# A change to a kernel

A Trainium2 kernel in Tile. Each change is traced through the code before it is run; then its result is given, and at the end why.

## The inputs

From the reference program:

~~~python
D_MODEL = 1024
BATCH = 1
SEQ = 512
DEPTH = 2
GRID_W = 64
CTX_LEN = 256
EPS = 1e-6
NA_HEADS = 8
NA_HEAD_DIM = 64
NA_WIDTH = NA_HEADS * NA_HEAD_DIM
NA_WIN_R = 8
NA_WIN_C = 16
NA_QBLOCK_C = 16
NA_KBAND_C = NA_QBLOCK_C + NA_WIN_C
POOL_WINDOWS = (2, 4, 8, 16)
POOL_GROUP = 128
POOL_WIDTH = POOL_GROUP * len(POOL_WINDOWS)
MLA_HEADS = 8
MLA_NOPE = 64
MLA_ROPE = 32
MLA_V = 64
MLA_Q_RANK = 512
MLA_KV_RANK = 256
MLA_QBLOCK = 128
ROPE_BASE = 10000.0
N_BRANCH = 3
BRANCH_W = 512
D_FF = 2816
CONV_W = 3
IN_SIZES = (NA_WIDTH, NA_WIDTH, NA_WIDTH, POOL_WIDTH, MLA_Q_RANK, MLA_KV_RANK, MLA_ROPE, N_BRANCH * D_MODEL)
IN_COLS = 3 * NA_WIDTH + POOL_WIDTH + MLA_Q_RANK + MLA_KV_RANK + MLA_ROPE + N_BRANCH * D_MODEL
kernel_name = 'hybrid_dit_na_pool_mla_block'
_drawn_inputs = setup_inputs
def setup_inputs(seed: int = 0) -> dict:
    key = jax.random.key(seed)
    ks = jax.random.split(key, 24)
    f32 = jnp.float32
    def nrm(k, shape, s):
        return jax.random.normal(k, shape, f32) * s
    def gain(k, n):
        return 1.0 + 0.05 * jax.random.normal(k, (DEPTH, n), f32)
    return {
        'x': nrm(ks[0], (BATCH, SEQ, D_MODEL), 1.0),
        'c': nrm(ks[1], (BATCH, D_MODEL), 1.0),
        'ctx': nrm(ks[2], (BATCH, CTX_LEN, D_MODEL), 1.0),
        'c_ctx': nrm(ks[3], (D_MODEL,), 1.0),
        'w_ada': nrm(ks[4], (DEPTH, D_MODEL, 6 * D_MODEL), 0.5 * D_MODEL ** -0.5),
        'b_ada': nrm(ks[5], (DEPTH, 6 * D_MODEL), 0.02),
        'norm_pre1': gain(ks[6], D_MODEL),
        'norm_post1': gain(ks[7], D_MODEL),
        'norm_pre2': gain(ks[8], D_MODEL),
        'norm_post2': gain(ks[9], D_MODEL),
        'w_in': nrm(ks[10], (DEPTH, D_MODEL, IN_COLS), D_MODEL ** -0.5),
        'na_rpb': nrm(ks[11], (DEPTH, NA_HEADS, 2 * NA_WIN_R - 1, 2 * NA_WIN_C - 1), 0.1),
        'pool_w': nrm(ks[12], (DEPTH, len(POOL_WINDOWS), POOL_GROUP, POOL_GROUP), POOL_GROUP ** -0.5),
        'pool_scale': 1.0 + 0.1 * jax.random.normal(ks[13], (DEPTH, POOL_WIDTH), f32),
        'mla_q_norm': gain(ks[14], MLA_Q_RANK),
        'w_uq': nrm(ks[15], (DEPTH, MLA_Q_RANK, MLA_HEADS * (MLA_NOPE + MLA_ROPE)), MLA_Q_RANK ** -0.5),
        'mla_kv_norm': gain(ks[16], MLA_KV_RANK),
        'w_ukv': nrm(ks[17], (DEPTH, MLA_KV_RANK, MLA_HEADS * (MLA_NOPE + MLA_V)), MLA_KV_RANK ** -0.5),
        'w_branch': nrm(ks[18], (DEPTH, N_BRANCH, BRANCH_W, D_MODEL), BRANCH_W ** -0.5),
        'w_o': nrm(ks[19], (DEPTH, D_MODEL, D_MODEL), D_MODEL ** -0.5),
        'w_up': nrm(ks[20], (DEPTH, D_MODEL, 2 * D_FF), D_MODEL ** -0.5),
        'conv_w': nrm(ks[21], (DEPTH, CONV_W, 2 * D_FF), CONV_W ** -0.5),
        'conv_b': nrm(ks[22], (DEPTH, 2 * D_FF), 0.02),
        'w_down': nrm(ks[23], (DEPTH, D_FF, D_MODEL), D_FF ** -0.5),
    }
def setup_inputs(seed=0):
    import zlib
    import numpy as np
    out = dict(_drawn_inputs(seed))
    spreads = {}
    factors = {'norm_post1': 2.743,
     'norm_post2': 2.789,
     'na_rpb': 8.0,
     'mla_q_norm': 8.0,
     'mla_kv_norm': 8.0,
     'conv_b': 5.55}
    for name, (base, spread) in spreads.items():
        noise = np.random.default_rng([zlib.crc32(name.encode()), seed]).standard_normal(out[name].shape)
        drawn = base * np.exp(spread * noise) if base else spread * noise
        out[name] = jnp.asarray(drawn.astype(out[name].dtype))
    for name, factor in factors.items():
        out[name] = (out[name] * factor).astype(out[name].dtype)
    return out
~~~

## The kernel

This version passes the check below. Parts that the changes do not touch are left out, as marked.

~~~python
import math
from contextlib import ExitStack
import concourse.bass as bass
import concourse.tile as tile
from concourse import mybir
from concourse.masks import make_identity
F32 = mybir.dt.float32
F32R = mybir.dt.float32r
AF = mybir.ActivationFunctionType
ALU = mybir.AluOpType
AX = mybir.AxisListType
PSUM = bass.MemoryType.PSUM
DRAM = bass.MemoryType.DRAM
D = 1024
KD = 8
SX = 512
SC = 256
NL = 2
EPS = 1e-6
FF = 2816
NFT = FF // 128
NEG = -1.0e30
HP = 100
BC = 704
PACE0, PACE1 = 12000.0, 6000.0
POOL_NORM = ()
# ... lines 27 to 33 stand in the diff
NWIN = 47
BIAS_OF_BLOCK = (0, 1, 1, 2)
BAND0 = (0, 8, 24, 32)
class Need:
    def __init__(self, reads=(), takes=(), at=0.0):
        self.reads, self.takes, self.at = reads, takes, at
class Sched:
    HOP = 230.0
    SLACK = 1500.0
    def __init__(self):
        self.t = 0.0
        self.ready, self.last, self.slots, self.slot_of = {}, {}, {}, {}
        self.busy = {}
        self.npool, self.by = 0, {}
        self.back, self.end = None, 0.0
    def pool(self, pool, bufs):
        return _Pool(self, pool, bufs)
    def took(self, key, bufs, name):
        sl = self.slots.setdefault(key, [])
        war = 0.0
        if len(sl) >= bufs:
            old = min(sl, key=lambda x: self.last.get(x, 0.0))
            sl.remove(old)
            war = self.last.get(old, 0.0)
        sl.append(name)
        self.ready[name] = self.last[name] = war
    def free_at(self, key, bufs):
        sl = self.slots.get(key, [])
        return 0.0 if len(sl) < bufs else min(self.last.get(x, 0.0) for x in sl) + self.HOP
    def put(self, eng, start, dur):
        q = self.busy.setdefault(eng, [])
        while len(q) > 40:
            q.pop(0)
        lo = q[0][0] if q else 0.0
        start = max(start, lo)
        for n, (a, b) in enumerate(q):
            if start + dur <= a:
                q.insert(n, (start, start + dur))
                return start + dur
            start = max(start, b)
        q.append((start, start + dur))
        return start + dur
    def op(self, eng, dur, outs, ins, late=0.0):
        t = 0.0
        for x in ins + outs:
            if x in self.ready:
                t = max(t, self.ready[x] + (120.0 if self.by.get(x) == eng else 200.0))
        e = self.end = self.put(eng, t, dur)
        for x in ins + outs:
            if x in self.ready:
                self.last[x] = max(self.last[x], e)
        for x in outs:
            if x in self.ready:
                self.ready[x], self.by[x] = e + late, eng
    def pe(self, dur, out, ins):
        for x in ins:
            if x in self.ready:
                self.t = max(self.t, self.ready[x] + self.HOP)
        if out in self.ready:
            self.t = max(self.t, self.ready[out])
        self.t += dur
        for x in ins + [out]:
            if x in self.ready:
                self.last[x] = max(self.last[x], self.t)
        if out in self.ready:
            self.ready[out], self.by[out] = self.t, "T"
    def when(self, w):
        t = w.at
        for x in w.reads:
            t = max(t, self.ready.get(x.name, 0.0) + self.HOP + self.SLACK)
        for p, tag, bufs in w.takes:
            t = max(t, p.free_at(tag, bufs))
        return t
    def step(self, u):
        w = next(u[3])
        u[2] = w if callable(w) or isinstance(w, Need) else self.t + w
    def run(self, gens):
        live = [[p, n, 0.0, g] for n, (p, g) in enumerate(gens)]
        while live:
            best = None
            for u in live + ([self.back] if self.back else []):
                w = u[2]
                if callable(w):
                    if not w():
                        continue
# ... lines 119 to 142 left out
class _Pool:
    def __init__(self, sch, pool, bufs):
        self.sch, self.pool, self.bufs = sch, pool, bufs
        sch.npool += 1
        self.id = sch.npool
    def tile(self, shape, dt, tag=None, bufs=None, name=None):
        kw = {} if bufs is None else {"bufs": bufs}
        t = self.pool.tile(shape, dt, tag=tag or name, name=name, **kw)
        self.sch.took((self.id, tag or name), bufs or self.bufs, t.name)
        return t
    def free_at(self, tag, bufs):
        return self.sch.free_at((self.id, tag), bufs or self.bufs)
class _Eng:
# ... lines 156 to 158 left out
    def __getattr__(self, op):
        f = getattr(self.eng, op)
        def call(*a, **kw):
            r = f(*a, **kw)
            outs, ins, n, psum, ptr = [], [], 0, False, 0
            for k, v in list(enumerate(a)) + list(kw.items()):
                if hasattr(v, "shape") and hasattr(v, "name"):
                    (outs if k in ("out", "accum_out", 0) else ins).append(v.name)
                    m = 1
                    for d in v.shape[1:]:
# ... lines 169 to 172 left out
            if self.key == "D":
                self.sch.op("D", 4.0 * n * kw["out"].shape[0] / DRATE, outs, ins, 2000.0)
# ... lines 175 to 185 left out
class _NC:
    def __init__(self, sch, nc):
        self.vector = _Eng(sch, "V", nc.vector)
        self.scalar = _Eng(sch, "A", nc.scalar)
        self.gpsimd = _Eng(sch, "P", nc.gpsimd)
        self.sync = _Eng(sch, "D", nc.sync)
        self.tensor = nc.tensor
def body(tc, I, out):
    sch = Sched()
    nc = _NC(sch, tc.nc)
    es = ExitStack()
    def mm(out, lhsT, rhs, start, stop):
        n = 1
        for d in rhs.shape[1:]:
            n *= d
        sch.pe(max(n, 256) * 0.4167 + 2.5 if rhs.dtype == F32R else max(n, 16) * 1.667, out.name, [lhsT.name, rhs.name])
        nc.tensor.matmul(out=out, lhsT=lhsT, rhs=rhs, start=start, stop=stop)
    def tr(out, in_):
        sch.pe(109, out.name, [in_.name])
        nc.tensor.transpose(out=out, in_=in_, identity=ident)
    const = es.enter_context(tc.tile_pool(name="const", bufs=1))
    dram = es.enter_context(tc.tile_pool(name="dram", bufs=1, space=DRAM))
    wp = sch.pool(es.enter_context(tc.tile_pool(name="wp", bufs=1)), 1)
    sm = es.enter_context(tc.tile_pool(name="sm", bufs=8))
    ad = es.enter_context(tc.tile_pool(name="ad", bufs=1))
    psum = {}
    pes = [ExitStack()]
    def psum_pools(name, nmm, n1):
        pes[0].close()
        pes[0] = ExitStack()
        psum["mm"] = sch.pool(pes[0].enter_context(tc.tile_pool(name="mm" + name, bufs=nmm, space=PSUM, reuse_waits="tile")), nmm)
        if n1:
            psum["p1"] = sch.pool(pes[0].enter_context(tc.tile_pool(name="p1" + name, bufs=n1, space=PSUM, reuse_waits="tile")), n1)
    class _P:
        def __init__(self, k):
            self.k = k
        def tile(self, *a, **kw):
            return psum[self.k].tile(*a, **kw)
        def free_at(self, tag, bufs):
            return psum[self.k].free_at(tag, bufs)
    pmm, ps1 = _P("mm"), _P("p1")
    MM, P1 = (pmm, "mm", None), (ps1, "p1", None)
    psum_pools("h", 3, 2)
    man = ExitStack()
    man.enter_context(tc.manual_schedule(engines={mybir.EngineType.PE}))
    ident = const.tile([128, 128], F32, name="ident")
    make_identity(tc.nc, ident)
    ones = const.tile([128, 128], F32, name="ones")
    nc.vector.memset(ones, 1.0)
    sel = const.tile([128, 4], F32, name="sel")
    nc.vector.memset(sel, 0.0)
    nc.vector.memset(sel[:, 0:1], 1.0)
    nc.vector.memset(sel[:, 3:4], 1.0)
    mhalf = const.tile([128, 8], F32, name="mhalf")
    nc.vector.memset(mhalf, -0.5)
    rope_c = const.tile([128, 768], F32, name="rope_c")
    xs = [dram.tile([SX, D], F32, name=f"xs{i}") for i in range(3)]
    cs = [dram.tile([SC, D], F32, name=f"cs{i}") for i in range(2)]
    moda = [dram.tile([2, 6 * D], F32, name=f"moda{i}") for i in range(NL)]
    accd = [dram.tile([8, 128, 768], F32, name=f"accd{i}") for i in range(NL)]
    gated = [dram.tile([8, 128, 768], F32, name=f"gated{i}") for i in range(NL)]
    cnt = {"lo": 0}
    def split(src, n, hi, lo, eng=None, scale=None):
        if scale is not None:
            nc.scalar.activation(out=hi, in_=src, func=AF.Copy, scale=scale)
            nc.vector.scalar_tensor_tensor(out=lo, in0=src, scalar=scale, in1=hi.bitcast(F32),
                                           op0=ALU.mult, op1=ALU.subtract)
            return
        nc.scalar.copy(out=hi, in_=src)
        cnt["lo"] += 1
        e = eng or (nc.gpsimd if cnt["lo"] % 3 == 0 else nc.vector)
        e.tensor_sub(out=lo, in0=src, in1=hi.bitcast(F32))
    class W:
        def __init__(self, src, shape, scale=None):
            self.src, self.shape, self.scale = src, shape, scale
            self.raw = self.w = None
            self.n = 1
            for s_ in shape:
                self.n *= s_
        def dma(self):
# ... lines 266 to 277 stand in the diff
                else:
                    r = lambda t: t[:, :n].rearrange("p (a k c) -> p a k c", a=self.shape[0], k=self.shape[1])
                self.w, self.whi, self.wlo = (r(hi), r(lo)), hi, lo
            return self.w
    def dense(tasks):
        ws = []
        for w, _ in tasks:
            if w is not None and w not in ws:
                ws.append(w)
        pos = {id(w): n for n, w in enumerate(ws)}
        def ahead(n):
            for m in range(n, min(n + 2, len(ws))):
                ws[m].dma()
            if n < len(ws):
                ws[n].prep()
        ahead(0)
        seen = set()
        for w, g in tasks:
            if w is not None:
                w.prep()
                if id(w) not in seen:
                    seen.add(id(w))
                    ahead(pos[id(w)] + 1)
                yield Need([w.whi, w.wlo], [MM])
            yield from g(w.w if w is not None else None)
    def parts(T):
        return [(0, SX), (SX, T)] if T > SX else [(0, T)]
    def mm3(ps, w, mov, nk, T):
        (wh, wl), (mh, ml) = w, mov
        n = 0
        for k in range(nk):
            for ww, mv in ((wh, ml), (wh, mh), (wl, mh)):
                for a, b in parts(T):
                    mm(out=ps[:, a:b], lhsT=ww[:, k, :], rhs=mv[:, k, a:b], start=n == 0, stop=n == 3 * nk - 1)
                n += 1
            if k < nk - 1:
                yield 0
    def evac(ps, hi, lo, scale=None):
        if scale is None:
            nc.scalar.copy(out=hi, in_=ps)
            nc.vector.tensor_sub(out=lo, in0=ps, in1=hi.bitcast(F32))
        else:
            nc.scalar.activation(out=hi, in_=ps, func=AF.Copy if isinstance(scale, float) else AF.Identity, scale=scale)
            nc.vector.scalar_tensor_tensor(out=lo, in0=ps, scalar=scale, in1=hi.bitcast(F32),
                                           op0=ALU.mult, op1=ALU.subtract)
    def rstd_of(ss, ss2=None):
        r = sm.tile([128, 1], F32, tag="rstd", name="rstd")
        nc.gpsimd.tensor_scalar(out=r, in0=ss, scalar1=1.0 if ss2 is None else ss2, scalar2=D * EPS,
                                op0=ALU.mult if ss2 is None else ALU.add, op1=ALU.add)
        nc.gpsimd.tensor_tensor(out=r, in0=r, in1=mhalf[:, 0:1], op=ALU.pow)
        return r
    st = const.tile([128, 8, 2], F32, name="st")
    tch = sm.tile([128, 16], F32, tag="tch", bufs=2, name="tch")
    cin = sm.tile([128, 16], F32, tag="cin", bufs=1, name="cin")
    nc.sync.dma_start(out=cin, in_=I["c2"])
    nc.scalar.activation(out=tch, in_=cin, func=AF.Tanh, scale=0.5)
    nc.vector.scalar_tensor_tensor(out=tch, in0=tch, scalar=1.0, in1=cin, op0=ALU.add, op1=ALU.mult)
    nc.vector.tensor_scalar_mul(out=st.rearrange("p k s -> p (k s)"), in0=tch, scalar1=0.5)
    def ada_end(l, ch, ps, ns):
        sec, half = ch // 2, ch % 2
        gain = {1: "norm_pre1", 2: "norm_post1", 4: "norm_pre2", 5: "norm_post2"}.get(sec)
        cols = slice(ch * 512, (ch + 1) * 512)
        bt = ad.tile([2, 512], F32, tag="adab", bufs=1, name="adab")
        nc.sync.dma_start(out=bt, in_=I["b_ada2"][l, :, cols])
        rt = ad.tile([2, 512], F32, tag="adar", bufs=1, name="adar")
        nc.vector.tensor_add(out=rt, in0=ps[0:2, :], in1=bt)
        if gain is not None:
            gt = ad.tile([2, 512], F32, tag="adag", bufs=1, name="adag")
            nc.sync.dma_start(out=gt, in_=I[gain][l, :, half * 512:(half + 1) * 512])
            nc.gpsimd.tensor_scalar(out=gt, in0=gt, scalar1=32.0, scalar2=None, op0=ALU.mult)
            add = 1.0 if sec in (1, 4) else 0.0
            nc.vector.scalar_tensor_tensor(out=rt, in0=rt, scalar=add, in1=gt, op0=ALU.add, op1=ALU.mult)
        nc.sync.dma_start(out=moda[l][0:ns, cols], in_=rt[0:ns])
    def ada_raw(l, ch, q):
        raw = wp.tile([128, 1024], F32, tag="raw", bufs=3, name="rawa")
        nc.sync.dma_start(out=raw, in_=I["w_ada"][l, ch, q])
        return raw
    def ada_back(items, pace):
        for l, ch, ns in items:
            accs = [ad.tile([128, 512], F32, tag="adacc", bufs=2, name="adacc") for _ in range(ns)]
            for q in range(4):
                raw = ada_raw(l, ch, q)
                yield Need([raw])
                for k in (2 * q, 2 * q + 1):
                    w = raw[:, (k % 2) * 512:(k % 2 + 1) * 512]
                    for s in range(ns):
                        sc = st[:, k, s:s + 1]
# ... lines 365 to 372 left out
            for s in range(ns):
                mm(out=ps[0:2, :], lhsT=sel[:, 2 * s:2 * s + 2], rhs=accs[s], start=s == 0, stop=s == ns - 1)
# ... lines 375 to 391 left out
            ps = ps1.tile([128, 512], F32, tag="p1", name="hps")
            for k in range(4):
                tr(ps[:, k * 128:(k + 1) * 128], t[:, (4 * g + k) * 128:(4 * g + k + 1) * 128])
            pv = ps.rearrange("p (k c) -> p k c", k=4)
            evac(pv, hhi[:, 4 * g:4 * g + 4, tt * 128:(tt + 1) * 128], hlo[:, 4 * g:4 * g + 4, tt * 128:(tt + 1) * 128])
    def softmax_tail(P, n, s):
        r = sm.tile([128, 1], F32, tag="rs", name="rs")
        nc.vector.reciprocal(out=r, in_=s)
        nc.vector.tensor_scalar_mul(out=P[:, :n], in0=P[:, :n], scalar1=r)
    def transpose_n(P, n):
        ps = ps1.tile([128, 512], F32, tag="p1", name="tps")
        for i in range(n):
            tr(ps[:, i * 128:(i + 1) * 128], P[:, i * 128:(i + 1) * 128])
        return ps
    def first2(w0, w1, mov, T, dst):
        ws = (w0.prep(), w1.prep())
        for _ in ws:
            dst.append(pmm.tile([128, 1024], F32, tag="mm", name="f2ps"))
        bounds = [(a, a + 256) for a in range(0, T, 256)]
        n = [0, 0]
        for a, b in bounds:
            tts = range(a // 128, b // 128)
            yield lambda: all(t in tokens for t in tts)
            yield Need(at=max(tokens[t] for t in tts) + sch.HOP)
            for q in range(2):
                (wh, wl), (mh, ml) = ws[q], mov
                c = 0
                for k in range(8):
                    for ww, mv in ((wh, ml), (wh, mh), (wl, mh)):
                        mm(out=dst[q][:, a:b], lhsT=ww[:, k, :], rhs=mv[:, k, a:b], start=c == 0, stop=c == 23)
                        c += 1
                yield 0
    tokens = {}
    def token_chain(g, tt):
        yield from g
        tokens[tt] = sch.end
    SIDES = ("left", "right")
    hes = ExitStack()
    hp = hes.enter_context(tc.tile_pool(name="hp0", bufs=1, side="left", reuse_waits="tile"))
    hhi = hp.tile([128, KD, 768], F32R, tag="hhi", name="hhi")
    hlo = hp.tile([128, KD, 768], F32R, tag="hlo", name="hlo")
    f2 = []
    with tc.tile_pool(name="pre0", bufs=1, side="right", reuse_waits="tile") as pre:
        pre = sch.pool(pre, 1)
        sel34 = pre.tile([34, 2], F32, name="sel34")
        nc.vector.memset(sel34, 0.0)
        nc.vector.tensor_copy(out=sel34[0:2], in_=ident[0:2, 0:2])
        nc.vector.tensor_copy(out=sel34[32:34], in_=ident[32:34, 32:34])
        st34 = pre.tile([128, 8, 34], F32R, name="st34")
        nc.gpsimd.memset(st34.bitcast(F32), 0.0)
        nc.vector.tensor_copy(out=st34[:, :, 0:2], in_=st)
        nc.vector.tensor_sub(out=st34[:, :, 32:34], in0=st, in1=st34[:, :, 0:2].bitcast(F32))
        adac = pre.tile([128, 3, 8], F32, name="adac")
        nc.sync.dma_start(out=adac, in_=I["ada_c"])
        nc.vector.tensor_scalar(out=adac[:, 0], in0=adac[:, 0], scalar1=32.0, scalar2=None, op0=ALU.mult)
        nc.vector.tensor_scalar(out=adac[:, 1], in0=adac[:, 1], scalar1=1.0, scalar2=None, op0=ALU.add)
        NRAW = 5
        xnt = pre.tile([128, KD, 768], F32, tag="xnt", name="xnt")
        raws, xin = {}, {}
        def raw_load(n):
            if n < 16:
                raws[n] = pre.tile([128, 1024], F32, tag="raw0", bufs=NRAW, name="raw0")
                nc.sync.dma_start(out=raws[n], in_=I["w_ada0"][n // 2, n % 2])
        def x_load(i):
            xin[i] = pre.tile([128, D], F32, tag="xt", bufs=6, name="xt")
            src, r = (I["x"], i) if i < 4 else (I["ctx"], i - 4)
            nc.sync.dma_start(out=xin[i], in_=src[r * 128:(r + 1) * 128, :])
        w0 = [W(I["w_in"][0, W_U + 3 - n], (8, 128)) for n in range(2)]
        for f, n in START:
            (raw_load, x_load, lambda n: w0[n].dma())[f](n)
        ahl, evs, col = {}, {}, {}
        def x_prep(i):
            xt = xin[i]
            ss = sm.tile([128, 1], F32, tag="ss", name="ss")
            sq = pre.tile([128, D], F32, tag="sq", name="sq")
            nc.scalar.activation(out=sq, in_=xt, func=AF.Square, accum_out=ss)
            r = rstd_of(ss)
            nc.vector.tensor_scalar_mul(out=xt, in0=xt, scalar1=r)
        def x_turn(i):
# ... lines 471 to 481 stand in the diff
                ahl[n] = hi, lo
        def ada_mm(n):
            if n >= 16:
                return
            b, q = n // 2, n % 2
            if q == 0:
                evs[b] = [ps1.tile([128, 512], F32, tag="p1", name="adaps")]
# ... lines 489 to 511 stand in the diff
                nc.scalar.activation(out=hhi[:, b, c], in_=xnt[:, b, c], func=AF.Identity, scale=A, bias=B)
                nc.vector.tensor_scalar(out=xnt[:, b, c], in0=xnt[:, b, c], scalar1=A, scalar2=B, op0=ALU.mult, op1=ALU.add)
                nc.vector.tensor_sub(out=hlo[:, b, c], in0=xnt[:, b, c], in1=hhi[:, b, c].bitcast(F32))
        def u_mm(b):
            if b == 0:
                f2.extend(pmm.tile([128, 1024], F32, tag="mm", name="f2ps") for _ in range(2))
            for c in (slice(0, SX), slice(SX, 768)):
                for q in range(2):
                    wh, wl = w0[q].prep()
                    for n, (ww, mv) in enumerate(((wh, hhi), (wl, hhi), (wh, hlo))):
                        mm(out=f2[q][:, c], lhsT=ww[:, b, :], rhs=mv[:, b, c], start=b + n == 0, stop=b + n == 9)
        ada_split(0)
# ... lines 524 to 556 stand in the diff
        last = l == NL - 1
        TA = 768
        TQ = SX if last else 768
        NTT = TQ // 128
        h = (hhi, hlo)
        sA, sB = SIDES if l == 0 else SIDES[::-1]
        def pool_(st_, name, side, bufs=1):
            return sch.pool(st_.enter_context(tc.tile_pool(name=f"{name}{l}", bufs=bufs, side=side, reuse_waits="tile")), bufs)
        def win(i, scale=None):
            return W(I["w_in"][l, i], (8, 128), scale)
        if l == 0:
            nc.sync.dma_start(out=rope_c, in_=I["rope_c"])
        gn = sm.tile([128, 10], F32, tag="gn", bufs=2, name="gn")
        nc.sync.dma_start(out=gn, in_=I["gains"][l])
        qn, kvn, pscale = gn[:, 0:4], gn[:, 4:6], gn[:, 6:10]
        nc.vector.tensor_scalar_mul(out=qn, in0=qn, scalar1=ATT_SCALE)
        def gate(w, tgt):
            ps = pmm.tile([128, 1024], F32, tag="mm", name="gps")
            yield from mm3(ps, w, h, 8, TQ)
            nc.scalar.activation(out=tgt, in_=ps[:, :TQ], func=AF.Tanh, scale=0.5)
        def branch(w, o, tg):
            ps = pmm.tile([128, 1024], F32, tag="mm", name="mps")
            yield from mm3(ps, w, o, 4, TQ)
            return nc.vector.scalar_tensor_tensor(out=tg, in0=tg, scalar=1.0, in1=ps[:, :TQ], op0=ALU.add, op1=ALU.mult)
        OFF = ((16, 0, SX), (16 + SX + 16, SX, SC))
        NP = 16 + SX + 16 + (SC + 16 if not last else 0)
        strs = OFF[:1] if last else OFF
        pbe = ExitStack()
        pb = pool_(pbe, "pb", sB)
        ophi = pb.tile([128, 4, TQ], F32R, tag="ophi", name="ophi")
        oplo = pb.tile([128, 4, TQ], F32R, tag="oplo", name="oplo")
        pool_d = {}
        def pool_u(g, ps=None):
            def run(w):
                p = ps
                if p is None:
                    p = pmm.tile([128, 1024], F32, tag="mm", name="ups")
                    yield from mm3(p, w, h, 8, TQ)
                eng = nc.vector if g > 1 else nc.gpsimd
                u = pb.tile([128, 816], F32, tag="u", bufs=2, name="u")
                eng.memset(u[:, :NP], 0.0)
                for o, t0, n in strs:
                    nc.scalar.copy(out=u[:, o:o + n], in_=p[:, t0:t0 + n])
                s = u
                for step in range(g + 1):
                    s2 = pb.tile([128, 816], F32, tag="s", bufs=2, name="s")
                    eng.memset(s2[:, 0:8], 0.0)
                    eng.memset(s2[:, NP - 8:NP], 0.0)
                    if step == 0:
                        eng.tensor_add(out=s2[:, 8:NP - 8], in0=s[:, 7:NP - 9], in1=s[:, 8:NP - 8])
                    else:
                        q = 1 << (step - 1)
                        eng.tensor_add(out=s2[:, 8:NP - 8], in0=s[:, 8 - q:NP - 8 - q], in1=s[:, 8 + q:NP - 8 + q])
                    s = s2
                ic = pb.tile([128, 768], F32, tag="ic", bufs=2, name="ic")
                nc.sync.dma_start(out=ic, in_=I["icnt"][g:g + 1, :].to_broadcast([128, 768]))
                dd = pb.tile([128, 768], F32, tag="dd", bufs=2, name="dd")
                for o, t0, n in strs:
                    nc.vector.tensor_mul(out=dd[:, t0:t0 + n], in0=s[:, o:o + n], in1=ic[:, t0:t0 + n])
                    nc.vector.tensor_sub(out=dd[:, t0:t0 + n], in0=dd[:, t0:t0 + n], in1=u[:, o:o + n])
                dh = pb.tile([128, 1, TQ], F32R, tag="dh", bufs=4, name="dh")
                dl = pb.tile([128, 1, TQ], F32R, tag="dl", bufs=4, name="dl")
                split(dd[:, :TQ], TQ, dh[:, 0], dl[:, 0], nc.vector)
                pwr = pb.tile([128, 128], F32, tag="pwr", bufs=4, name="pwr")
                nc.sync.dma_start(out=pwr, in_=I["pool_w"][l, g])
                pwh = pb.tile([128, 1, 128], F32R, tag="pwh", bufs=4, name="pwh")
                pwl = pb.tile([128, 1, 128], F32R, tag="pwl", bufs=4, name="pwl")
                split(pwr, 128, pwh[:, 0], pwl[:, 0], nc.vector)
                pool_d[g] = (pwh, pwl), (dh, dl)
            return run
        def pool_mix(g):
            def run(_):
                ps = pmm.tile([128, 1024], F32, tag="mm", name="pwps")
                yield from mm3(ps, *pool_d[g], 1, TQ)
                evac(ps[:, :TQ], ophi[:, g], oplo[:, g], pscale[:, g:g + 1])
            return run
        def blk(t):
            return t.rearrange("p (b r c) -> p b r c", b=8, r=8)
        def rowm(t):
            return t.rearrange("p (r b c) -> p b r c", b=8, r=8)
        def evac_na(ps, hi, lo, T):
            evac(rowm(ps[:, :SX]), blk(hi[:, :SX]), blk(lo[:, :SX]))
            if T > SX:
                evac(ps[:, SX:T], hi[:, SX:T], lo[:, SX:T])
        qkvt = {}
        def na_proj(p, which):
            def run(w):
                T = TQ if which == "q" else TA
                ps = pmm.tile([128, 1024], F32, tag="mm", name=which + "ps")
                yield from mm3(ps, w, h, 8, T)
                if which != "v":
                    hi = na.tile([128, 768], F32R, tag="qkv", bufs=10, name=which + "h")
                    lo = na.tile([128, 768], F32R, tag="qkv", bufs=10, name=which + "l")
                    evac_na(ps, hi, lo, T)
                    qkvt[p, which] = (hi, lo)
                    return
                v = na.tile([128, 768], F32, tag="qkv", bufs=10, name="v")
                nc.scalar.copy(out=blk(v[:, :SX]), in_=rowm(ps[:, :SX]))
                nc.scalar.copy(out=v[:, SX:], in_=ps[:, SX:TA])
                qkvt[p, "v"] = v
            return run
        def na_vt(p):
            def run(_):
# ... lines 660 to 663 left out
                for i0 in range(0, 10, 4):
# ... lines 665 to 668 left out
                    nc.scalar.copy(out=vt[:, i0:i0 + n, :], in_=tp[:, :n * 128].rearrange("p (k c) -> p k c", k=n))
# ... lines 670 to 674 left out
        def na_unit(p, e, j):
# ... lines 676 to 678 left out
            rows = slice(64 * e, 64 * e + 64)
# ... lines 680 to 687 left out
            for c0 in (0, 256):
                k0 = 8 * BAND0[j] if c0 == 0 else SX
                for n, (a, b) in enumerate(((0, 1), (0, 0), (1, 0))):
                    mm(out=S[:, c0:c0 + 256], lhsT=(qh, ql)[a][rows, 128 * j:128 * j + 128],
                       rhs=(kh, kl)[b][rows, k0:k0 + 256], start=n == 0, stop=n == 2)
# ... lines 693 to 708 left out
            nc.scalar.copy(out=PT, in_=tp)
            yield Need([PT])
            for i in range(4):
                iv = 2 * j + i if i < 2 else 6 + i
                mm(out=ops[rows, j * 128:(j + 1) * 128], lhsT=vt[:, iv, rows], rhs=PT[:, i * 128:(i + 1) * 128],
# ... lines 714 to 718 left out
        def na_ctx_unit(p, e):
# ... lines 720 to 722 left out
            rows = slice(64 * e, 64 * e + 64)
            S = ps1.tile([128, 512], F32, tag="p1", name="Sc")
            for qt in range(2):
                for n, (a, b) in enumerate(((0, 1), (0, 0), (1, 0))):
                    mm(out=S[:, qt * 256:(qt + 1) * 256], lhsT=(qh, ql)[a][rows, SX + qt * 128:SX + (qt + 1) * 128],
                       rhs=(kh, kl)[b][rows, SX:768], start=n == 0, stop=n == 2)
# ... lines 729 to 742 left out
            nc.scalar.copy(out=PT, in_=tp)
            yield Need([PT], [P1])
            opc = ps1.tile([128, 512], F32, tag="p1", name="opc")
            for qt in range(2):
                for i in range(2):
                    mm(out=opc[rows, qt * 128:(qt + 1) * 128], lhsT=vt[:, 8 + i, rows],
                       rhs=PT[:, (2 * qt + i) * 128:(2 * qt + i + 1) * 128], start=i == 0, stop=i == 1)
            evac(opc[rows, 0:256], nahi[rows, p, SX:768], nalo[rows, p, SX:768])
# ... lines 751 to 814 left out
        for p in range(4):
            us = [(e, j) for e in range(2) for j in range(4)] + ([] if last else [("c", 0), ("c", 1)])
            for e, j in us:
                units.append((p, (lambda p=p, j=j: na_ctx_unit(p, j)) if e == "c" else (lambda p=p, e=e, j=j: na_unit(p, e, j))))
        def stream():
            while units:
                p = units[0][0]
                if p not in ready:
                    yield lambda p=p: p in ready
                    continue
# ... lines 825 to 844 left out
        def kr_task(w):
            ps = pmm.tile([128, 1024], F32, tag="mm", name="krps")
# ... lines 847 to 853 left out
        def c_task(key, i, T):
            def run(w):
                ps = pmm.tile([128, 1024], F32, tag="mm", name="cps")
# ... lines 857 to 868 left out
        def c_norm1(key, nt, T):
            def run(_):
# ... lines 871 to 873 left out
                for i in range(nb):
                    mm(out=ps[:, i:i + 1], lhsT=tot[:, i * 128:(i + 1) * 128], rhs=ones[:, 0:1], start=True, stop=True)
# ... lines 876 to 880 left out
                for i in range(nb):
                    rb = cr.tile([128, 128], F32, tag="rb", bufs=6, name="rb")
                    nc.gpsimd.tensor_scalar(out=rb, in0=ones, scalar1=rc[:, i:i + 1], scalar2=None, op0=ALU.mult)
                    cst[key, "rb"].append(rb)
                yield 0
            return run
        def c_norm2(key, nt, T, gg, dh, dl):
            def run(_):
                nb = T // 128
                yield Need(cst[key, "rb"], [MM])
                rs = pmm.tile([128, 1024], F32, tag="mm", name="rsps")
                for i in range(nb):
                    mm(out=rs[:, i * 128:(i + 1) * 128], lhsT=cst[key, "rb"][i], rhs=ident, start=True, stop=True)
# ... lines 894 to 927 left out
        for e, ro in ((0, 64), (1, 32)):
            kk = krt[ro:ro + 32]
            nc.scalar.copy(out=Kt[e][0][ro:ro + 32], in_=kk)
            nc.vector.tensor_sub(out=Kt[e][1][ro:ro + 32], in0=kk, in1=Kt[e][0][ro:ro + 32].bitcast(F32))
        ml = pool_(mes, "ml", sB, 2)
        V = ml.tile([128, 6, 8, 128], F32R, tag="V", bufs=1, name="V")
        def v_task(w):
            wvh, wvl = w
            for tt in range(6):
                ps = ps1.tile([128, 512], F32, tag="p1", name="vps")
                n = 0
                for k in range(2):
                    for a, b in ((ckh, wvl), (ckh, wvh), (ckl, wvh)):
                        mm(out=ps, lhsT=a[:, k, tt * 128:(tt + 1) * 128], rhs=b[:, k, :], start=n == 0, stop=n == 5)
# ... lines 942 to 947 left out
        def piece(wk, mov, nk, a, b, res):
            yield Need((), [P1])
            ps = ps1.tile([128, 512], F32, tag="p1", name="pps")
            res.append(ps[:, :b - a])
            n = 0
            for k in range(nk):
                for ww, mv in ((0, 1), (0, 0), (1, 0)):
                    mm(out=res[-1], lhsT=wk[ww][:, k, :], rhs=mov[mv][:, k, a:b], start=n == 0, stop=n == 3 * nk - 1)
# ... lines 956 to 959 left out
        def rope_task(g):
            def run(w):
                rh = ml.tile([128, TQ], F32R, tag="rh", bufs=1, name="rh")
                rl = ml.tile([128, TQ], F32R, tag="rl", bufs=1, name="rl")
                for a, b in parts(TQ):
                    ts = []
                    for q, tab in enumerate((rope_c, rope_s)):
# ... lines 967 to 970 left out
                        ts.append(t[:, :b - a])
                    nc.gpsimd.tensor_add(out=ts[0], in0=ts[0], in1=ts[1])
                    nc.scalar.copy(out=rh[:, a:b], in_=ts[0])
# ... lines 974 to 976 left out
        def pair_task(p):
            def run(w):
                for key, mov, nk, k0, T in (("k", (ckh, ckl), 2, 4, TA), ("q", (cqh, cql), 4, 0, TQ)):
                    hi = ml.tile([128, T], F32R, tag=key + "h", bufs=1, name=key + "h")
                    lo = ml.tile([128, T], F32R, tag=key + "l", bufs=1, name=key + "l")
                    for a, b in parts(T):
                        r = []
                        yield from piece((w[0][:, k0:], w[1][:, k0:]), mov, nk, a, b, r)
                        evac(r[0], hi[:, a:b], lo[:, a:b])
                    staged[key] = (hi, lo)
# ... lines 987 to 1006 left out
        def scores(hd, qp, q2):
            e = hd % 2
            kr0, kr1 = KR[e]
            S = pmm.tile([128, 1024], F32, tag="mm", name="S")
            mx = sm.tile([128, 6], F32, tag="mx", name="mxm")
            P = ml.tile([128, 768], F32, tag="P", bufs=NP_, name="P")
            if q2 is not None:
                qs = slice(qp * 256 + q2 * 128, qp * 256 + (q2 + 1) * 128)
                for n, (a, b) in enumerate(((0, 1), (0, 0), (1, 0))):
                    for c0, c1 in ((0, SX), (SX, 768)):
                        mm(out=S[:, c0:c1], lhsT=Qt[e][a][kr0:kr1, qs], rhs=Kt[e][b][kr0:kr1, c0:c1], start=n == 0, stop=n == 2)
# ... lines 1018 to 1020 left out
            else:
                for z in range(2):
                    for n, (a, b) in enumerate(((0, 1), (0, 0), (1, 0))):
                        mm(out=S[:, z * 256:(z + 1) * 256], lhsT=Qt[e][a][kr0:kr1, SX + z * 128:SX + (z + 1) * 128],
# ... lines 1025 to 1044 left out
        def apply(hd, qp):
# ... lines 1046 to 1071 left out
            for i in range(nkt):
                for t in (pth, ptl):
                    mm(out=po[:, 0:256], lhsT=V[:, k0 + i, hd, :], rhs=t[:, i, :], start=n == 0, stop=n == 2 * nkt - 1)
                    n += 1
            o1 = ml.tile([128, 256], F32, tag="o1", bufs=1, name="o1")
            nc.scalar.copy(out=o1[0:64], in_=po[64:128, 0:256])
# ... lines 1078 to 1104 left out
        mhi = mt.tile([128, KD, 768], F32R, tag="mhi", name="mhi")
        mlo = mt.tile([128, KD, 768], F32R, tag="mlo", name="mlo")
# ... lines 1107 to 1109 left out
        for p in range(4):
            nc.scalar.copy(out=omhi[:, p], in_=om[:, p])
# ... lines 1112 to 1127 left out
        with tc.tile_pool(name=f"mg{l}", bufs=2, side=sB, reuse_waits="tile") as mg_:
            mg_ = sch.pool(mg_, 2)
            def mla_merge(d):
                def m(w):
# ... lines 1132 to 1139 left out
                    late.append((d, ac))
# ... lines 1141 to 1155 left out
        with tc.tile_pool(name=f"wo{l}", bufs=1, side=sA, reuse_waits="tile") as wo:
# ... lines 1157 to 1171 left out
            def wo_task():
                G = [load_mod(l, 2, s, wo, f"m2{s}") for s in range(NTT // 4 + (NTT % 4 > 0))]
                for hf in range(2):
# ... lines 1175 to 1179 left out
                    for tt in range(NTT):
                        ps = pmm.tile([128, 1024], F32, tag="mm", name="yps")
                        n = 0
                        for k in range(8):
                            for a, b in ((mhi, ws[k][1]), (mhi, ws[k][0]), (mlo, ws[k][0])):
                                mm(out=ps[:, 0:512], lhsT=a[:, k, tt * 128:(tt + 1) * 128], rhs=b,
# ... lines 1186 to 1211 left out
        def up_task(n):
            def run(w):
                if n < 2:
                    ps = f2[n]
                else:
                    ps = pmm.tile([128, 1024], F32, tag="mm", name="ffps")
# ... lines 1218 to 1237 left out
                for hf in range(2):
# ... lines 1239 to 1243 left out
                    wd.append((wh, wl))
                gts[it] = (gh, gl, wd)
            return run
        def down(tt, its, first):
            ps = pmm.tile([128, 1024], F32, tag="mm", name="dps")
            for hf in range(2):
                n = 0
                for it in its:
                    gh, gl, wd = gts[it]
                    for a, b in ((gh, wd[hf][1]), (gh, wd[hf][0]), (gl, wd[hf][0])):
                        mm(out=ps[:, hf * 512:(hf + 1) * 512], lhsT=a[:, tt * 128:(tt + 1) * 128], rhs=b,
# ... lines 1255 to 1257 left out
            if first:
                nc.scalar.copy(out=y[:, tt], in_=ps)
# ... lines 1260 to 1269 left out
        for gi, gs in enumerate(groups):
            its = list(range(it, it + gs))
            tasks += up[2 * it:2 * it + 2]
            if pend is not None:
                tasks.append((None, down_task(pend, pend[0] == 0)))
# ... lines 1275 to 1283 left out
        with tc.tile_pool(name=f"po{l}", bufs=1, side=sA, reuse_waits="tile") as po_:
# ... lines 1285 to 1288 left out
            def end_down():
                parts3 = {}
                def half(tt, hf, its):
                    if (tt, hf) not in parts3:
                        parts3[tt, hf] = pmm.tile([128, 1024], F32, tag="mm", name="dps")
                    ps = parts3[tt, hf]
                    for it in its:
                        gh, gl, wd = gts[it]
                        for n, (a, b) in enumerate(((gh, wd[hf][1]), (gh, wd[hf][0]), (gl, wd[hf][0]))):
                            mm(out=ps[:, 0:512], lhsT=a[:, tt * 128:(tt + 1) * 128], rhs=b,
# ... lines 1299 to 1347 left out
def _arrays(i):
# ... lines 1349 to 1370 left out
    rows = np.broadcast_to(r8, (8, 8))
    qr = np.concatenate([rows.ravel()] * 2)[:, None]
    kr_ = np.concatenate([rows.ravel()] * 4)[None, :]
# ... lines 1374 to 1377 left out
    for j in (0, 1, 3):
# ... lines 1379 to 1384 left out
        rp.append(padded[:, :, rr, rc].reshape(2, 8, 128, 256))
# ... lines 1386 to 1404 left out
    ab = lambda t: np.stack([t[..., :FF].reshape(t.shape[:-1] + (NFT, 128)), t[..., FF:].reshape(t.shape[:-1] + (NFT, 128))], -2)
    wu = ab(f["w_up"]).reshape(2, 8, 128, 44, 128)
    a["w_up"] = c(wu.transpose(0, 3, 2, 1, 4).reshape(2, 44, 128, 1024))
    cw = np.concatenate([f["conv_w"], f["conv_b"][:, None, :]], 1)
    a["conv"] = c(ab(cw).reshape(2, 4, 44, 128).transpose(0, 3, 2, 1))
# ... lines 1410 to 1421 left out
    for win in (2, 4, 8, 16):
        r = []
        for L in (SX, SC):
            tt = np.arange(L)
            r.append(1.0 / (np.clip(tt + win // 2, 0, L) - np.clip(tt - win // 2, 0, L)))
        ic.append(np.concatenate(r))
    a["icnt"] = c(np.stack(ic).astype(np.float32))
    return a
def kernel(**inputs):
# ... lines 1431 to 1435 left out
    for name, a in _arrays(inputs).items():
        arrays[f"in_{name}"] = a
        I[name] = nc.dram_tensor(f"in_{name}", a.shape, mybir.dt.from_np(a.dtype), kind="ExternalInput").ap()
# ... lines 1439 to 1443 left out
~~~

## The check

Each version is built for the chip and then run in the instruction-level simulator with its race detector on. The run must end, and the outputs must be finite and agree with the reference within bounds. A version can fail by a data race, a semaphore race, a deadlock, NaN or inf, wrong values, a read of memory that it has not written, or a refusal by the build. The simulator fills memory that was never written with NaN and refuses most reads of bytes that still belong to an earlier tile. Tile gives a tile its slot at its first write; tiles of one tag take their slots in the order in which the code first writes them, while other ready work may be reordered; a deadlock over slots is found when the kernel is built.

## Change 1, to the kernel above

~~~diff
--- before.py
+++ after.py
@@ -27,7 +27,8 @@
 KGAP = 800.0
 T_PRI, S_PRI, K_PRI = 2, 0, 1
 DRATE = 360.0
-APOOL = (1, 5, 9, 13)
+APOOL = (7, 9, 11, 13)
+NF, XDVE = 4, (1, 3, 5)
 START = [(0, 0), (1, 0), (0, 1), (1, 1), (1, 2), (1, 3), (1, 4), (1, 5), (0, 2), (2, 0), (0, 3), (2, 1), (0, 4)]
 ATT_SCALE = 96 ** -0.5
 W_Q, W_K, W_V, W_U, W_CQ, W_CKV, W_KR, W_G = 0, 4, 8, 12, 16, 20, 22, 23
@@ -266,12 +267,12 @@
             if self.raw is None:
                 self.raw = wp.tile([128, 1024], F32, tag="raw", bufs=3, name="raw")
                 nc.sync.dma_start(out=self.raw[:, :self.n], in_=self.src)
-        def prep(self):
+        def prep(self, pool=wp):
             if self.w is None:
                 self.dma()
                 n = self.n
-                hi = wp.tile([128, 1024], F32R, tag="whl", bufs=4, name="whi")
-                lo = wp.tile([128, 1024], F32R, tag="whl", bufs=4, name="wlo")
+                hi = pool.tile([128, 1024], F32R, tag="whl", bufs=4, name="whi")
+                lo = pool.tile([128, 1024], F32R, tag="whl", bufs=4, name="wlo")
                 split(self.raw[:, :n], n, hi[:, :n], lo[:, :n], scale=self.scale)
                 if len(self.shape) == 2:
                     r = lambda t: t[:, :n].rearrange("p (k c) -> p k c", k=self.shape[0])
@@ -471,11 +472,12 @@
             ps = pmm.tile([128, 1024], F32, tag="mm", name="xps")
             for k in range(KD):
                 tr(ps[:, k * 128:(k + 1) * 128], xin[i][:, k * 128:(k + 1) * 128])
-            nc.scalar.copy(out=xnt[:, :, i * 128:(i + 1) * 128], in_=ps.rearrange("p (k c) -> p k c", k=KD))
+            (nc.vector.tensor_copy if i in XDVE else nc.scalar.copy)(out=xnt[:, :, i * 128:(i + 1) * 128],
+                                                                     in_=ps.rearrange("p (k c) -> p k c", k=KD))
         def ada_split(n):
-            if n < 16:
-                hi = pre.tile([128, 1024], F32R, tag="ahl", bufs=8, name="ahi")
-                lo = pre.tile([128, 1024], F32R, tag="ahl", bufs=8, name="alo")
+            if 2 * NF <= n < 16:
+                hi = pre.tile([128, 1024], F32R, tag="ahl", bufs=6, name="ahi")
+                lo = pre.tile([128, 1024], F32R, tag="ahl", bufs=6, name="alo")
                 nc.scalar.copy(out=hi, in_=raws[n])
                 (nc.gpsimd if n in APOOL else nc.vector).tensor_sub(out=lo, in0=raws[n], in1=hi.bitcast(F32))
                 raw_load(n + NRAW)
@@ -489,23 +491,34 @@
             ps = evs[b][0]
             for kk in range(4):
                 k = 4 * q + kk
+                if b < NF:
+                    mm(out=ps[0:2, 0:256], lhsT=st[:, k, :], rhs=raws[n][:, kk * 256:(kk + 1) * 256], start=k == 0, stop=k == 7)
+                    continue
                 for x, w in enumerate(ahl[n]):
                     mm(out=ps[0:34, 0:256], lhsT=st34[:, k, :], rhs=w[:, kk * 256:(kk + 1) * 256],
                        start=k + x == 0, stop=k + x == 8)
+            if b < NF:
+                raw_load(n + NRAW)
             if q:
+                rows = 2 if b < NF else 34
                 ev = pre.tile([34, 256], F32, tag="ev", bufs=2, name="ev")
-                nc.vector.tensor_copy(out=ev, in_=ps[0:34, 0:256])
-                evs[b].append(ev)
+                nc.vector.tensor_copy(out=ev[0:rows], in_=ps[0:rows, 0:256])
+                evs[b].append(ev[0:rows])
         def column(b):
             if b >= KD:
                 return
             ps, ev = evs[b]
             for z in range(2):
-                mm(out=ps[:, 256 + 2 * z:258 + 2 * z], lhsT=ev[:, z * 128:(z + 1) * 128], rhs=sel34, start=True, stop=True)
-            ab = pre.tile([128, 4], F32, tag="ab", bufs=3, name="ab")
+                mm(out=ps[:, 256 + 2 * z:258 + 2 * z], lhsT=ev[:, z * 128:(z + 1) * 128], rhs=sel34[0:ev.shape[0]], start=True, stop=True)
+            ab = pre.tile([128, 4], F32, tag="ab", bufs=4, name="ab")
             nc.vector.tensor_scalar(out=ab[:, 0:2], in0=ps[:, 256:258], scalar1=adac[:, 1, b:b + 1],
                                     scalar2=adac[:, 0, b:b + 1], op0=ALU.add, op1=ALU.mult)
             nc.vector.tensor_scalar(out=ab[:, 2:4], in0=ps[:, 258:260], scalar1=adac[:, 2, b:b + 1], scalar2=None, op0=ALU.add)
+            col[b] = ab
+        def mod(b):
+            if b >= KD:
+                return
+            ab = col[b]
             for s in range(2):
                 c = slice(0, SX) if s == 0 else slice(SX, 768)
                 A, B = ab[:, s:s + 1], ab[:, 2 + s:3 + s]
@@ -524,33 +537,37 @@
         x_prep(0)
         ada_split(1)
         x_prep(1)
+        ada_mm(0)
         x_turn(0)
-        ada_mm(0)
         x_prep(2)
+        ada_mm(1)
         x_turn(1)
         x_prep(3)
-        ada_mm(1)
+        x_prep(4)
         x_turn(2)
+        x_turn(3)
+        column(0)
         ada_split(2)
-        x_prep(4)
-        x_turn(3)
-        ada_split(3)
         x_prep(5)
+        ada_mm(2)
         x_turn(4)
         x_turn(5)
-        column(0)
-        w0[0].prep()
-        ada_mm(2)
-        w0[1].prep()
+        mod(0)
+        ada_split(3)
+        ada_mm(3)
+        w0[0].prep(pre)
         ada_split(4)
-        ada_mm(3)
+        w0[1].prep(pre)
         ada_split(5)
+        column(1)
+        mod(1)
         for b in range(KD):
             ada_mm(2 * b + 4)
             ada_mm(2 * b + 5)
-            column(b + 1)
             ada_split(2 * b + 6)
             ada_split(2 * b + 7)
+            column(b + 2)
+            mod(b + 2)
             u_mm(b)
     sch.background(ada_back([(0, ch, 2) for ch in range(4, 12)], PACE0))
     for l in range(NL):
~~~

### Trace

1. Hunks in order.
 - Constants: `APOOL` becomes (7, 9, 11, 13). `NF, XDVE = 4, (1, 3, 5)` are new names.
 - `W.prep` takes `pool=wp`, and the two `whl` tiles come from that pool.
 - `x_turn`: i in 1, 3, 5 evacuates its two-bank `mm` tile with `nc.vector.tensor_copy`.
 - `ada_split`: acts only for 8 <= n < 16; tag `ahl` goes from 8 to 6 slots.
 - `ada_mm`: for b < 4 multiplies fp32 `st` by `raws[n]`, then calls `raw_load(n + NRAW)`; `ev` is cut to 2 or 34 rows.
 - `column`: `sel34[0:ev.shape[0]]`, `ab` with 4 slots, result stored in `col[b]`. The rest becomes `mod(b)`.
 - Driver: a new order of x_prep, x_turn, ada_mm, column, mod, split and prep.

2. Does every raw tile get loaded before it is read? `START` holds (0,0) to (0,4), so raws 0 to 4 are loaded. `ada_split(0)` to `ada_split(7)` now do nothing, so their `raw_load` is gone. It is replaced by the line under `if b < NF`: ada_mm(0) loads 5, (1) loads 6, (2) loads 7, (3) loads 8. Loop b=0 runs ada_mm(4) and (5), loading 9 and 10. b=1 runs ada_mm(6) and (7), loading 11 and 12; then `ada_split(8)` and (9) load 13 and 14. b=2: split(10) loads 15, and later calls stop at `if n < 16`. Each index is loaded once, in rising order, and the replaced tile n has its readers issued just above. Five slots suffice.

3. Does each split matmul find its operands? `ahl[8]` and `ahl[9]` are made at b=1 by 2b+6 and 2b+7, and read at b=2 by 2b+4 and 2b+5. The last are splits 14 and 15 at b=4, read at b=5. For n < 8 the `continue` skips the `ahl[n]` lookup.
 The six `ahl` slots: 8 and 9 take four and 10 takes two. 11 needs the pair of 8, whose reader ada_mm(8) comes earlier in the same trip. 12 and 13 at b=3 need the pairs of 9 and 10, read by ada_mm(9) at b=2 and ada_mm(10) at the head of b=3. No tile waits on a later reader, so no slot cycle appears.

4. Fp32 matmul shapes. `lhsT=st[:, k, :]` is [128, 2] F32 and `raws[n][:, kk*256:...]` is [128, 256] F32; the output is `ps[0:2, 0:256]`, 1 KiB of one bank. Both operands have one dtype, as in the kernel's existing `sel`/`accs` matmul. `start=k == 0` fires once at n=2b, and `stop=k == 7` at the end of n=2b+1. Numerically this is the product that the hi/lo rows approximated, so precision is not lost.

5. Are unwritten rows of `ev` read? For b < 4 the copy writes `ev[0:rows]` with rows=2 and `evs[b].append(ev[0:rows])` stores only that view. `column` contracts over 2 partitions with `sel34[0:2]`, which is the 2x2 identity from `ident[0:2, 0:2]`. Thus out[m, s] = ev[s, m]. For b >= 4 all 34 rows are written by the M=34 matmul, and `sel34[0:34]` adds the high and low rows. No NaN enters.

6. Accumulation bits. `column` writes columns 256 to 259 of the same bank with `start=True`. The Trainium skill's PSUM page says that such a start clears the bits, not the data, of the whole bank in the written quadrants. The group in columns 0 to 255 has already ended, since `ev` is copied after k=7, and the z=1 start leaves z=0's data. The `ps` of each b is its own `p1` tile, so no other open group shares the bank.

7. Two `p1` slots under PE order. evs[0] opens at ada_mm(0) and column(0) finishes it. evs[1] opens at ada_mm(2), after column(0). column(1) precedes ada_mm(4), which opens evs[2] in evs[0]'s slot. In the loop, column(b+2) follows ada_mm(2b+4) and (2b+5), the next pair coming a trip later. At most two are held, and the `ab` reads that release them wait on nothing issued later. `ev` with two slots follows the same order.

8. Is `xnt` complete when `mod` reads it? x_turn(0) to x_turn(5) all stand before `mod(0)`, and x_prep(3), (4), (5) each stand before their turn. `mod` reads `xnt[:, b, 0:768]`, written by ScalarE for 0, 2, 4 and VectorE for 1, 3, 5. VectorE may read PSUM and write SBUF, with one tensor input here. `mod`'s in-place write of `xnt` follows ScalarE's read of it, and Tile orders both.

9. `u_mm(b)` against `mod(b)`: mod(0) and mod(1) precede the loop, and trip b issues mod(b+2) before u_mm(b). Trip 5 issues mod(7), in time for u_mm(7); trips 6 and 7 return at `b >= KD`. `col[b]` is set by `column(b)` before each mod; at most two `ab` tiles are alive against four slots. The two `f2` tiles are taken at u_mm(0), after all six x_turns, within three `mm` slots.

10. Does `w0` outlive `pre`? `w0[0].prep(pre)` and `w0[1].prep(pre)` make four tiles in four slots. `u_mm` calls `prep()` with the default, but `self.w` is set, so it returns the same views. The last matmul reading them is u_mm(7), in the `with`. `pool_u` given `ps` never uses its `w`. The lines that list the layer's tasks are left out. `pre` is already the `_Pool` wrapper, and `wp` exists when the class is defined.

11. Space per partition, with 32-byte padding. `pre`: sel34 32, st34 1088, adac 96, xnt 24576, raw0 20480, xt 24576, sq 4096, ahl 24576, whl 16384, ev 2048, ab 128; sum 118080. `hp0` 49152 gives 167232. `wp` raw 12288 and whl 16384 give 195904. `const` 512+512+32+32+3072+64 = 4224 gives 200128. `ad` 2048*3+4096 = 10240 gives 210368. Printed `sm` tags: rstd 256, tch 128, cin 64, ss 256, rs 256, mx 256, gn 128 = 1344, giving 211712. The SBUF page's limit is about 208 KiB, so about 1,100 bytes remain for tags in omitted lines. Growth is 8 KiB plus one `ab` slot. The printed lines fit; the margin is the thin point.

12. Remaining: `APOOL` 9, 11, 13 send SBUF-only subtractions to GpSimd, and 7 is never reached. The PE order mm0, turn0, mm1, turn1 to turn3, col0, mm2, turn4, turn5, mm3, col1 asks for nothing issued later.

13. Weighing: no ordering, slot or value fault was found. The riskiest new access is the two-row `ev` in a 34-row tile, closed by `evs[b].append(ev[0:rows])` together with `sel34[0:ev.shape[0]]`. The remaining danger is a build refusal for space, since unseen small tags could use up about 1,100 bytes. The printed sum fits, so a pass is forecast.

Verdict before the run: it passes the check (chance of passing: 80 in 100).

### Result

The version passed the check.

## Why change 1 passed

A near version read memory that it had not written, or went out of bounds:

~~~text
RuntimeError: Attempt to read data for sbuf tensor xnt_129 (id: 19) accessed memory that's uninitialized
~~~

From that version to this one:

~~~diff
--- before.py
+++ after.py
@@ -515,4 +515,9 @@
                                     scalar2=adac[:, 0, b:b + 1], op0=ALU.add, op1=ALU.mult)
             nc.vector.tensor_scalar(out=ab[:, 2:4], in0=ps[:, 258:260], scalar1=adac[:, 2, b:b + 1], scalar2=None, op0=ALU.add)
+            col[b] = ab
+        def mod(b):
+            if b >= KD:
+                return
+            ab = col[b]
             for s in range(2):
                 c = slice(0, SX) if s == 0 else slice(SX, 768)
@@ -548,4 +553,5 @@
         x_turn(4)
         x_turn(5)
+        mod(0)
         ada_split(3)
         ada_mm(3)
@@ -555,4 +561,5 @@
         ada_split(5)
         column(1)
+        mod(1)
         for b in range(KD):
             ada_mm(2 * b + 4)
@@ -561,4 +568,5 @@
             ada_split(2 * b + 7)
             column(b + 2)
+            mod(b + 2)
             u_mm(b)
     sch.background(ada_back([(0, ch, 2) for ch in range(4, 12)], PACE0))
~~~

The place most easily broken is the first modulation of `xnt`. `x_turn(i)` fills `xnt[:, :, i * 128:(i + 1) * 128]`, so columns 512 to 767 exist only after `x_turn(4)` and `x_turn(5)`. The driver issues `column(0)` right after `x_turn(3)`, when only columns 0 to 511 have been written.

`column(0)` now ends at `col[b] = ab` and touches only `ps`, `ev`, `sel34`, `adac` and `ab`, never `xnt`. The reads of `xnt[:, b, c]`, whose second trip has `c = slice(SX, 768)`, stand in `mod`, and `mod(0)` follows `x_turn(5)`.

In the near version the `for s in range(2)` loop was still the tail of `column`. Its `column(0)` therefore read `xnt[:, 0, 512:768]` before the code had issued either writer. The message names `xnt_129` as uninitialized. It does not name the instruction: likely the ScalarE `activation` of the s=1 trip, the first there to read those columns.

The deciding rule comes from the code and the message: Tile orders a read behind writes already issued, and a writer issued later gives it nothing to wait for.

On a chip. No chip run of this version is shown, and a pass in the simulator leaves that open.

The trace in hindsight. Step 8 decided it: all six `x_turn` calls stand before `mod(0)`, so each of the 768 columns has its writer first. Step 9 closes the other half, `mod(b+2)` before the `u_mm` that needs it.

Step 13 ranks a different access first, "the two-row `ev` in a 34-row tile". The near version's run shows the sharper risk was the `xnt` read, which step 8 had already closed.

Recounted: 118080 bytes for `pre`, 211712 for the printed lines, about 1,100 left for the omitted ones; the raw, `ahl` and `p1` sequences also hold.

The result settles the doubt about space in step 11, where omitted tags could have used the roughly 1,100 bytes left, and step 10's doubt over the left-out task lines.

To carry over. When a prologue is reordered so that a consumer is issued before some of the slice writers of its tile, list the columns written at that point and check every slice the consumer reads. Splitting off the part that needs only small operands is sound if the full-width reads stay behind the last writer.
